# A change to a kernel

A Trainium2 kernel in Tile. Each change is traced through the code before it is run; then its result is given, and at the end why.

## The inputs

From the reference program:

~~~python
D_MODEL = 1024
BATCH = 1
SEQ = 256
DEPTH = 1
SB_WIDTH = D_MODEL // 2
SB_HEAD_DIM = 64
SB_HEADS = SB_WIDTH // SB_HEAD_DIM
SB_BLOCK = 128
HGRN_WIDTH = D_MODEL // 2
HGRN_HEAD_DIM = 128
HGRN_HEADS = HGRN_WIDTH // HGRN_HEAD_DIM
HGRN_CHUNK = 64
N_EXPERTS = 32
TOP_K = 4
D_FF = D_MODEL
SWIGLU_ALPHA = 1.702
SWIGLU_LIMIT = 7.0
EXPERT_BLOCK = 128
DEEPNORM_ALPHA = (2 * DEPTH) ** 0.25
DEEPNORM_BETA = (8 * DEPTH) ** -0.25
LN_EPS = 1e-5
RMS_EPS = 1e-6
IN_SPLITS = (SB_WIDTH, SB_WIDTH, SB_WIDTH, HGRN_WIDTH, HGRN_WIDTH, HGRN_WIDTH, HGRN_WIDTH, D_MODEL, D_MODEL)
IN_WIDTH = sum(IN_SPLITS)
GRID_W = 64
HEAD_DIM = 64
NA_HEADS = D_MODEL // 256
NA_WIDTH = NA_HEADS * HEAD_DIM
NA_KR_MAX = 8
NA_KC = 16
MLA_HEADS = D_MODEL // 128
MLA_NOPE = 64
MLA_ROPE = 32
MLA_V = 64
MLA_Q_RANK = 384
MLA_KV_RANK = 256
MLA_WIDTH = MLA_HEADS * MLA_V
ROPE_THETA = 10000.0
Q_BLOCK = 128
CONV_WIDTH = D_MODEL // 4
CONV_K = 3
D_MIX = NA_WIDTH + MLA_WIDTH + CONV_WIDTH
EPS = 1e-6
def setup_inputs(seed=0):
    out = dict(first_inputs(seed))
    for name, value in second_inputs(seed + 1).items():
        if name != "x":
            out[name + "_2"] = value
    return out
def setup_inputs(seed=0):
    import zlib
    import numpy as np
    out = dict(_drawn_inputs(seed))
    spreads = {}
    factors = {'hgrn_lb_logits': 8.0,
     'hgrn_norm_g': 6.514,
     'router_b': 6.779,
     'expert_b_up': 8.0,
     'expert_b_down': 8.0,
     'norm1_g_2': 3.602,
     'norm2_g_2': 3.8,
     'na_q_g_2': 8.0,
     'na_k_g_2': 8.0,
     'na_rpb_2': 8.0,
     'mla_q_a_g_2': 8.0,
     'mla_kv_a_g_2': 4.115,
     'mla_qn_g_2': 8.0,
     'mla_kn_g_2': 8.0,
     'mla_qr_g_2': 8.0,
     'mla_kr_g_2': 8.0,
     'conv_b_2': 64.0,
     'out_norm_g_2': 3.978}
    for name, (base, spread) in spreads.items():
        noise = np.random.default_rng([zlib.crc32(name.encode()), seed]).standard_normal(out[name].shape)
        drawn = base * np.exp(spread * noise) if base else spread * noise
        out[name] = __import__('jax').numpy.asarray(drawn.astype(out[name].dtype))
    for name, factor in factors.items():
        out[name] = (out[name] * factor).astype(out[name].dtype)
    return out
~~~

## The kernel

This version passes the check below. Parts that the changes do not touch are left out, as marked.

~~~python
import math
from contextlib import ExitStack, contextmanager
import numpy as np
import concourse.bass as bass
import concourse.tile as tile
from concourse import mybir
from concourse._compat import with_exitstack
F32 = mybir.dt.float32
F32R = mybir.dt.float32r
I32 = mybir.dt.int32
AF = mybir.ActivationFunctionType
OP = mybir.AluOpType
PSUM = bass.MemoryType.PSUM
P = 128
T = 256
D = 1024
NW = 6
NW2 = 5
ALPHA = 2.0 ** 0.25
BIG = 1.0e30
NL = 7
NE = 32
CAP = 64
def _const_blocks():
# ... lines 25 to 33 left out
        same = (s >> l) == (t >> l)
# ... lines 35 to 48 left out
    out, at, off = [], {}, 0
    for k, v in b.items():
        v = np.asarray(v, np.float32)
        out.append(v)
        at[k] = (off, v.shape[1])
        off += v.shape[1]
    return np.ascontiguousarray(np.concatenate(out, 1)), at
CONSTS, CAT = _const_blocks()
NSMALL = CAT["smask"][0]
_COLS = [("hng", 4), ("c", 8), ("n1g", 8), ("n2g", 8), ("naq", 1), ("nak", 1), ("qag", 3), ("kvag", 2), ("qcat", 1),
         ("kcat", 1), ("convw", 6), ("convb", 2), ("ong", 8), ("bada", 48), ("l1g", 8), ("l1b", 8)]
# ... lines 60 to 64 left out
def pack_cols(I):
# ... lines 66 to 71 left out
    cols = [c(I["hgrn_norm_g"]), c(I["c_2"]), c(I["norm1_g_2"]), c(I["norm2_g_2"]), rows(nq, nq), rows(nk, nk),
            c(I["mla_q_a_g_2"]), c(I["mla_kv_a_g_2"]), rows(I["mla_qn_g_2"], np.ones(32, np.float32)),
            rows(I["mla_kn_g_2"], np.ones(32, np.float32)), c(I["conv_w_2"]), c(I["conv_b_2"]), c(I["out_norm_g_2"]),
            c(I["b_ada_2"]), c(I["ln1_g"]), c(I["ln1_b"])]
# ... lines 76 to 84 left out
def rsqrt(nc, dst, ms, eps, t, scale=1.0):
    nc.vector.tensor_scalar(t, ms, scale, eps, op0=OP.mult, op1=OP.add)
    nc.scalar.activation(dst, t, AF.Ln)
    nc.scalar.activation(dst, dst, AF.Exp, scale=-0.5)
# ... lines 89 to 91 left out
def split(nc, pool, src, tag, hi_eng="act", lo_eng="dve"):
    hi = pool.tile(list(src.shape), F32R, name=tag + "h")
    lo = pool.tile(list(src.shape), F32R, name=tag + "l")
    split_into(nc, hi, lo, src, hi_eng, lo_eng)
    return hi, lo
def split_into(nc, hi, lo, src, hi_eng="act", lo_eng="dve"):
    if hi_eng == "act":
        nc.scalar.activation(hi, src, AF.Copy)
    elif hi_eng == "dve":
        nc.vector.tensor_copy(hi, src)
    else:
        nc.gpsimd.tensor_copy(hi, src)
    e = nc.vector if lo_eng == "dve" else nc.gpsimd
    e.tensor_tensor(lo, src, hi, op=OP.subtract)
# ... lines 106 to 110 left out
def after(tc, *insts):
    with ExitStack() as ctx:
        for i in insts:
            ctx.enter_context(tc.issue_after(i.ins))
        yield
def setup(ctx, tc, A):
    nc = tc.nc
    E = Env()
    E.nc, E.tc = nc, tc
    E.w2, E.turn = None, 0
    E.w = ctx.enter_context(tc.tile_pool(name="w", bufs=NW))
    E.c = ctx.enter_context(tc.tile_pool(name="c", bufs=1))
    nc.scalar.preload_act_table_set("natural_log_exp_and_others")
    E.ident = E.c.tile([P, P], F32, name="ident")
    nc.sync.dma_start(E.ident, A["consts"][:, 0:P])
    E.cols = E.c.tile([P, NCOL], F32, name="cols")
    nc.sync.dma_start(E.cols, A["cols"])
    return E
def colv(E, name, i=0, n=1, r=slice(None)):
    o = COL[name][0] + i
    return E.cols[r, o:o + n]
# ... lines 132 to 151 left out
def row_bcast(E, pool, src, n, name, **kw):
    t = pool.tile([P, n], F32, name=name, **kw)
    E.nc.sync.dma_start(t, bass.AP(tensor=src.tensor, offset=src.offset, ap=[[0, P], [1, n]]))
    return t
class LayerNorm:
    def __init__(self, E, tm):
        self.E, self.tm = E, tm
# ... lines 159 to 161 left out
            self.E.nc.vector.bn_stats(self.st[:, a, i], h[:, a, i * 256:(i + 1) * 256])
    def scales(self):
        nc, tm = self.E.nc, self.tm
        mv = tm.tile([P, 2, 2], F32, name="lnmv", bufs=1)
        rs = tm.tile([P, 2, 2], F32, name="lnrs", bufs=1)
# ... lines 167 to 177 stand in the diff
        sp2 = ctx.enter_context(tc.tile_pool(name="asp", bufs=2))
        tm = ctx.enter_context(tc.tile_pool(name="atm", bufs=2))
        pp = ctx.enter_context(tc.tile_pool(name="aps", bufs=2, space=PSUM))
        ectx = ctx.enter_context(ExitStack())
        ae = ectx.enter_context(tc.tile_pool(name="ae", bufs=1))
# ... lines 183 to 188 left out
        for c in range(0, 8, 2):
            ps = pp.tile([P, 2, T], F32, name="one")
            for j in range(2):
                for a in range(2):
                    nc.tensor.transpose(ps[:, j, a * P:(a + 1) * P], x[:, a, (c + j) * P:(c + j + 1) * P], E.ident)
            split_into(nc, xTh[:, c:c + 2], xTl[:, c:c + 2], ps)
        def proj_t(col):
            w = wsplit(win[:, col:col + 256])
            ps = pp.tile([P, 2, T], F32, name="pj")
# ... lines 198 to 201 left out
        def proj_n(col):
            w = wsplit(win[:, col:col + 256])
            ps = pp.tile([P, 2, T], F32, name="pj")
# ... lines 205 to 209 left out
        def sigm(e, ps):
            nc.scalar.activation(e, ps, AF.Exp, scale=-1.0)
            nc.vector.tensor_scalar(e, e, 2.0 ** 62, None, op0=OP.min)
            nc.scalar.activation(e, e, AF.Ln, bias=1.0)
            nc.scalar.activation(e, e, AF.Exp, scale=-1.0)
# ... lines 215 to 218 left out
        nc.sync.dma_start(lbr, bass.AP(tensor=A["hgrn_lb_logits"].tensor, offset=A["hgrn_lb_logits"].offset,
# ... lines 220 to 255 left out
        def gate_f(i, ps):
            cs = slice(i * 256, (i + 1) * 256)
            e = tm.tile([P, 2, T], F32, name="sg")
            sigm(e, ps)
            bc = lambda r: r[:, None, cs].to_broadcast([P, 2, 256])
            nc.vector.tensor_tensor(e, e, bc(oml), op=OP.mult)
            nc.vector.tensor_tensor(f[:, :, cs], e, bc(lb), op=OP.add)
            g = tm.tile([P, 2, T], F32, name="g", bufs=1)
            nc.scalar.activation(g, f[:, :, cs], AF.Ln)
            split_into(nc, gh[:, :, cs], gl[:, :, cs], g)
            nc.vector.tensor_scalar(f[:, :, cs], f[:, :, cs], -1.0, 1.0, op0=OP.mult, op1=OP.add)
        def silu_q(i, ps):
            e = tm.tile([P, 2, T], F32, name="sg")
            sigm(e, ps)
            nc.vector.tensor_tensor(qT[:, 2 * i:2 * i + 2], ps, e, op=OP.mult)
        def turn_k():
            for h in range(0, 4, 2):
                ps = pp.tile([P, 2, T], F32, name="one")
                for j in range(2):
                    for a in range(2):
                        nc.tensor.transpose(ps[:, j, a * P:(a + 1) * P], f[:, a, (h + j) * P:(h + j + 1) * P], E.ident)
                nc.scalar.activation(kT[:, h:h + 2], ps, AF.Copy)
        def copy_n(dst, i, ps):
            nc.scalar.activation(dst[:, :, i * 256:(i + 1) * 256], ps, AF.Copy)
        EX, SC, RS = {}, {}, {}
        def hg_e(h):
            hs = slice(h * P, (h + 1) * P)
            ex = ae.tile([P, 8, T], F32, name="ex", bufs=2)
            for a in range(2):
                lv = lev0 if a == 0 else lev1
                for n in range(2):
                    ps = pp.tile([P, 4, P], F32, name="one")
# ... lines 288 to 304 left out
                ps = pp.tile([P, 8, P], F32, name="big")
# ... lines 306 to 313 left out
            ps = pp.tile([P, 512], F32, name="one")
# ... lines 315 to 319 left out
            po = pp.tile([P, 512], F32, name="one")
# ... lines 321 to 326 left out
        def hg_n(h):
            pr = pp.tile([P, 512], F32, name="one")
            nc.tensor.matmul(pr[:, :T], meanm, RS[h], start=True, stop=True)
            rs = tm.tile([P, T], F32, name="rs", bufs=1)
# ... lines 331 to 334 left out
            z = pp.tile([P, 2, 512], F32, name="big")
# ... lines 336 to 350 left out
        def st_l(hp):
            z, s_ = Z[hp], S[hp]
            for hh in range(2):
                nc.tensor.matmul(z[:, hh, 0:384], K["negtri"], s_[:, hh], start=False, stop=False,
                                 skip_group_check=True)
                nc.tensor.matmul(z[:, hh, P:256], negones, s_[:, hh, 256:384], start=False, stop=True,
                                 skip_group_check=True)
            for b in (0, 256):
                nc.vector.tensor_tensor(z[:, :, b:b + P], z[:, :, b:b + P],
                                        K["cap"][:, None, :].to_broadcast([P, 2, P]), op=OP.min)
            nc.scalar.activation(s_, z[:, :, :384], AF.Exp)
        def st_v(hp):
            u = S[hp]
            po = pp.tile([P, 512], F32, name="one")
            for hh in range(2):
                h = 2 * hp + hh
                r = slice(hh * 64, hh * 64 + 64)
                nc.tensor.matmul(po[r, :T], sv[:, 0, h * 64:h * 64 + 64], u[:, hh, 0:256], start=True, stop=False)
                nc.tensor.matmul(po[r, P:T], sv[:, 1, h * 64:h * 64 + 64], u[:, hh, 256:384], start=False, stop=True)
            split_into(nc, osh[:, hp], osl[:, hp], po[:, :T])
        M = Modulation(E, A, (0,), lambda n: tm.tile([P, 512], F32, name=n, tag="sg"))
# ... lines 372 to 385 left out
        nc.scalar.activation(skT[:, 0:2], proj_t(SK), AF.Copy)
# ... lines 387 to 389 left out
        nc.scalar.activation(skT[:, 2:4], proj_t(SK + 256), AF.Copy)
# ... lines 391 to 395 left out
        nc.scalar.activation(sqT[:, 0:2], proj_t(SQ), AF.Copy, scale=0.125)
# ... lines 397 to 399 left out
        nc.scalar.activation(sqT[:, 2:4], proj_t(SQ + 256), AF.Copy, scale=0.125)
# ... lines 401 to 411 left out
        def gate_g(i, ps):
            e = tm.tile([P, 2, T], F32, name="sg")
# ... lines 414 to 416 left out
            split_into(nc, ogh[:, c], ogl[:, c], ohT[:, c])
# ... lines 418 to 429 left out
        ectx.close()
        h1 = open_h1()
        al2 = ctx.enter_context(tc.tile_pool(name="al2", bufs=1))
        def mod_step(n=1):
            for _ in range(n):
                M.step_sum(al2, pp, "one")
# ... lines 436 to 441 left out
        def branch(name, oh, ol, i):
            w = wsplit(A[name][0][:, i * 512:(i + 1) * 512])
            pss = [pp.tile([P, 2, T], F32, name="pj") for _ in range(2)]
# ... lines 445 to 449 left out
        for i in range(2):
            for jj, ps in enumerate(branch("w_branch_sb", osh, osl, i)):
# ... lines 452 to 456 left out
        for i in range(2):
            ee = []
            for jj in range(2):
                e = tm.tile([P, 2, T], F32, name="sg")
                sigm(e, proj_t(GH + (2 * i + jj) * 256))
                ee.append(e)
                mod_step()
            if i == 0:
                x = unit(E, xsrc)
                ln = LayerNorm(E, tm)
            for jj, ps in enumerate(branch("w_branch_hgrn", ogh, ogl, i)):
                c = slice(i * 4 + 2 * jj, i * 4 + 2 * jj + 2)
                nc.vector.tensor_tensor(ee[jj], ps, ee[jj], op=OP.mult)
# ... lines 470 to 480 stand in the diff
                    ts = slice(a * P, (a + 1) * P)
# ... lines 482 to 492 stand in the diff
        ps = pp.tile([P, 2, T], F32, name=tag)
        for j in range(2):
            for a in range(2):
                nc.tensor.transpose(ps[:, j, a * P:(a + 1) * P], src[:, a, (c + j) * P:(c + j + 1) * P], E.ident)
        copy(dst, c, ps)
class Experts:
    def __init__(self, E, A, pool):
        nc = E.nc
        self.E, self.A, self.wup, self.wdn = E, A, A["expert_w_up"][0], A["expert_w_down"][0]
        self.up_u, self.dn_u = {}, {}
# ... lines 503 to 508 stand in the diff
        nc.sync.dma_start(self.bdn, A["expert_b_down"][0])
        rc = pool.tile([P, 2 * P], F32, name="rc")
        o = CAT["slt"][0]
        nc.sync.dma_start(rc[:, :P], A["consts"][:, o:o + P])
        nc.gpsimd.memset(rc[:, P:], 1.0)
# ... lines 514 to 558 stand in the diff
    def bc(t):
# ... lines 560 to 576 stand in the diff
    nc.vector.tensor_tensor(eq, eq, cur, op=OP.mult)
    nc.vector.tensor_tensor(sel, gt, eq, op=OP.add)
    gates, pos = R.gates, R.pos
    ps = pp.tile([P, 3, NE], F32, name="t")
    nc.tensor.matmul(ps[:, 0], X.slt, sel[:, 0], start=True, stop=False)
    nc.tensor.matmul(ps[:, 1], X.ones, sel[:, 0], start=False, stop=False)
    nc.tensor.matmul(ps[:, 1], X.slt, sel[:, 1], start=False, stop=False)
    nc.tensor.matmul(ps[:, 2], X.ones, sel[:, 0], start=False, stop=False)
    nc.tensor.matmul(ps[:, 2], X.ones, sel[:, 1], start=False, stop=True)
    nc.vector.tensor_tensor(gates, lg, bc(m8[:, :, 0:1]), op=OP.subtract)
# ... lines 587 to 590 left out
    nc.vector.tensor_reduce(cnt, gates, op=OP.add, axis=mybir.AxisListType.X)
    nc.vector.reciprocal(cnt, cnt)
    nc.vector.tensor_tensor(gates, gates, bc(cnt), op=OP.mult)
    over = rp.tile([P, 2, NE], F32, name="over")
    mc = rp.tile([P, 1], F32, name="mc")
    flag = rp.tile([P, 1], I32, name="flag")
    nc.vector.scalar_tensor_tensor(pos, ps[:, 0:2], 1.0, sel, op0=OP.add, op1=OP.mult)
    nc.vector.tensor_scalar(pos, pos, -1.0, None, op0=OP.add)
    nc.vector.tensor_reduce(mc, ps[:, 2], op=OP.max, axis=mybir.AxisListType.X)
# ... lines 600 to 610 stand in the diff
    with ExitStack() as ctx:
        b1 = ctx.enter_context(tc.tile_pool(name="b1", bufs=1))
        pp = ctx.enter_context(tc.tile_pool(name="bps", bufs=1, space=PSUM))
        R = Env()
        R.hh = hh = b1.tile([P, 2, D], F32R, name="hh")
        R.hl = hl = b1.tile([P, 2, D], F32R, name="hl")
# ... lines 617 to 625 stand in the diff
                prep_sin(E)
                prep_bias(E, loaded)
        def b_down():
            gT = b1.tile([NE, T], F32, name="gT")
            ps = pp.tile([P, 2, P], F32, name="t")
            for a in range(2):
                nc.tensor.transpose(ps[:NE, a], gates[:, a], E.ident)
            nc.scalar.activation(gT, ps[:NE], AF.Copy)
            for a in range(2):
                for i in range(2):
                    ps = pp.tile([P, 512], F32, name="c")
                    nc.tensor.matmul(ps, gT[:, a * P:(a + 1) * P], X.bdn[:, i * 512:(i + 1) * 512], start=True,
                                     stop=True)
                    c = slice(i * 512, (i + 1) * 512)
# ... lines 640 to 656 stand in the diff
                for j in range(2):
                    cs_ = slice((c + j) * P, (c + j + 1) * P)
                    for a in range(2):
                        for part in (hh, hl):
                            nc.tensor.matmul(ps[:, j], part[:, a, cs_], dm[:, a].rearrange("p e s -> p (e s)"),
                                             start=(n == 0), stop=(n == 7))
                            n += 1
                for j in range(2):
                    g_, b_ = colv(E, "l1g", c + j), colv(E, "l1b", c + j)
                    if j == 0:
                        nc.scalar.activation(xg[:, c + j], ps[:, j], AF.Identity, bias=b_, scale=g_)
                    else:
                        nc.vector.tensor_scalar(xg[:, c + j], ps[:, j], g_, b_, op0=OP.mult, op1=OP.add)
            xgs[g] = xg
            Dm[g] = dg
        def prep_g(g):
            dg = Dm[g]
            for e in range(2):
                ps = pp.tile([P, 2, T], F32, name="t")
                for ee in range(2):
                    for a in range(2):
                        nc.tensor.transpose(ps[:, ee, a * P:(a + 1) * P],
                                            dg[:, a, 2 * e + ee].rearrange("p i s -> p (i s)"), E.ident)
                G = tm.tile([P, 2, T], F32, name="G", bufs=4)
                nc.scalar.activation(G, ps, AF.Copy)
                Gs[4 * g + 2 * e], Gs[4 * g + 2 * e + 1] = G[:, 0], G[:, 1]
        acts = {}
        def up(e):
            xg = xgs[e // 4]
            sl = slice((e % 4) * CAP, (e % 4 + 1) * CAP)
            ps = pp.tile([P, 2, 512], F32, name="up", bufs=2)
            sel_e = E.ident[0:NE, e:e + 1].to_broadcast([NE, CAP])
            for b in range(2):
                for i in range(2):
                    c = slice(b * 1024 + i * 512, b * 1024 + (i + 1) * 512)
                    nc.tensor.matmul(ps[i * 64:(i + 1) * 64, b], sel_e, bup[:, c], start=True, stop=False)
            for k in range(8):
                for b in range(2):
                    for i in range(2):
# ... lines 696 to 702 stand in the diff
            for b in range(2):
                for j in range(2):
                    nc.tensor.transpose(ps[:, 2 * b + j], act[:, b, j * P:(j + 1) * P], E.ident)
            aT = tm.tile([P, 4, P], F32, name="aT")
            nc.scalar.activation(aT, ps, AF.Copy)
            y = pp.tile([P, 512], F32, name="y")
            for c in range(8):
                b, i, j = c // 4, (c // 2) % 2, c % 2
                for oh in range(2):
                    nc.tensor.matmul(y[oh * 64:(oh + 1) * 64], aT[:, 2 * b + j, i * 64:(i + 1) * 64],
                                     dn_u[e][c // 2][:, c % 2, oh * 512:(oh + 1) * 512], start=(c == 0), stop=(c == 7))
            ys = tm.tile([P, 512], F32, name="ys")
            nc.scalar.activation(ys, y, AF.Copy)
            for a in range(2):
                for oh in range(2):
                    r = slice(oh * 64, (oh + 1) * 64)
                    pc = pp.tile([P, 512], F32, name="c", bufs=1)
                    nc.tensor.matmul(pc, Gs[e][r, a * P:(a + 1) * P], ys[r], start=True, stop=True)
# ... lines 721 to 742 stand in the diff
    s = tm.tile(shape, F32, name="sws" + n, bufs=1)
    l = tm.tile(shape, F32, name="swl" + n, bufs=1)
    act = tm.tile(shape, F32, name="act" + n)
    sl = (slice(None),) * (len(shape) - 1)
    nc.vector.tensor_scalar(g, ps[sl + (slice(0, None, 2),)], 7.0, None, op0=OP.min)
    sg = nc.scalar.activation(s, g, AF.Sigmoid, scale=1.702)
    nc.vector.tensor_scalar(l, ps[sl + (slice(1, None, 2),)], 7.0, -7.0, op0=OP.min, op1=OP.max)
# ... lines 750 to 765 stand in the diff
                    w8 = tm.tile([P, NE], F32, name="w8")
                    nc.vector.tensor_scalar(w8, it, at, None, op0=OP.is_equal)
                    nc.vector.tensor_mul(w8, w8, over[:, a])
                    wt = tm.tile([P, 1], F32, name="wt")
                    nc.vector.tensor_reduce(wt, w8, op=OP.add, axis=mybir.AxisListType.X)
                    ups = [pp.tile([P, 2, 512], F32, name="up", bufs=2) for _ in range(2)]
                    for j in range(4):
                        br = tm.tile([1, 512], F32, name="br")
                        nc.sync.dma_start(br, bup[bass.ds(e, 1), j * 512:(j + 1) * 512])
                        nc.tensor.matmul(ups[j // 2][:, j % 2], ones[0:1], br, start=True, stop=False)
                    for k in range(8):
                        for b in range(2):
                            u = tm.tile([P, D], F32, name="ou")
                            nc.sync.dma_start(u, wup[bass.ds(e, 1), k * P:(k + 1) * P, b * D:(b + 1) * D]
                                              .rearrange("o p c -> (o p) c"))
                            for j in range(2):
                                nc.tensor.matmul(ups[b][:, j], hT[:, k, a * P:(a + 1) * P],
                                                 u[:, j * 512:(j + 1) * 512], start=False, stop=(k == 7))
                    aT = tm.tile([P, 8, P], F32, name="oaT")
                    for b in range(2):
                        act = swiglu(nc, tm, ups[b], [P, 2, 256], "o")
                        ps = pp.tile([P, 4, P], F32, name="t")
                        for j in range(4):
                            nc.tensor.transpose(ps[:, j], act[:, j // 2, (j % 2) * P:(j % 2 + 1) * P], E.ident)
                        nc.scalar.activation(aT[:, 4 * b:4 * b + 4], ps, AF.Copy)
                    ys = [pp.tile([P, 512], F32, name=n) for n in ("y", "c")]
                    for c in range(8):
                        u = tm.tile([P, D], F32, name="ou")
                        nc.sync.dma_start(u, wdn[bass.ds(e, 1), c * P:(c + 1) * P, :].rearrange("o p c -> (o p) c"))
                        for j in range(2):
                            nc.tensor.matmul(ys[j], aT[:, c], u[:, j * 512:(j + 1) * 512], start=(c == 0), stop=(c == 7))
                    for j in range(2):
                        d = acc[:, a, j * 512:(j + 1) * 512]
                        nc.vector.scalar_tensor_tensor(d, ys[j], wt, d, op0=OP.mult, op1=OP.add)
def load_late(E, A, tmp):
    nc = E.nc
    o, w = CAT["grp"]
    E.grp = E.late.tile([P, w], F32, name="kgrp")
# ... lines 804 to 808 left out
    nc.sync.dma_start(gr, bass.AP(tensor=A["ropeg"].tensor, offset=A["ropeg"].offset, ap=[[0, P], [32, 2], [1, 32]]))
# ... lines 810 to 814 left out
    E.bias = E.late.tile([P, 2, 4, T], F32, name="nabias")
    z = A["rpbx"]
    for r in range(4):
        src = bass.AP(tensor=z.tensor, offset=z.offset + (3 - r) * 64, ap=[[28 * 64, 64], [7 * 64, 4], [1, T]])
        h = (r % 2) * 64
        nc.sync.dma_start(E.bias[h:h + 64, r // 2], src)
    return inv, gr, pos, ok
def prep_c(E, tmp, loaded):
# ... lines 823 to 830 left out
    E.cs = E.late.tile([P, 2, 2, 16], F32, name="cossin")
# ... lines 832 to 836 left out
    for i, quarter in ((0, 0.25), (1, 0.0)):
        d = E.cs[:, i]
# ... lines 839 to 847 left out
    E.ropeC = E.late.tile([P, 2, 2, 32], F32, name="ropeC")
    E.ropeS = E.late.tile([P, 2, 2, 32], F32, name="ropeS")
# ... lines 850 to 855 left out
def prep_sin(E):
    nc = E.nc
    last = nc.scalar.activation(E.cs, E.cs, AF.Sin)
    for i in range(2):
        for h in range(2):
            hs = slice(16 * h, 16 * h + 16)
            for t, k in ((E.ropeC, 0), (E.ropeS, 1)):
                nc.gpsimd.tensor_tensor(t[:, i, :, hs], t[:, i, :, hs], E.cs[:, k], op=OP.mult)
    return last
def prep_mod(E, A):
    nc = E.nc
    E.mod = E.c.tile([P, 48], F32, name="mod")
    E.cact = E.c.tile([P, 8], F32, name="cact")
    e = E.c.tile([P, 8], F32, name="cacte")
    cv = colv(E, "c", 0, 8)
    nc.scalar.activation(e, cv, AF.Exp, scale=-1.0)
    nc.vector.tensor_scalar(e, e, 2.0 ** 62, None, op0=OP.min)
    nc.scalar.activation(e, e, AF.Ln, bias=1.0)
    nc.scalar.activation(e, e, AF.Exp, scale=-1.0)
    nc.vector.tensor_mul(E.cact, cv, e)
    E.one = E.c.tile([P, 1], F32, name="one1")
    nc.vector.memset(E.one, 1.0)
def prep_bias(E, loaded):
    ok = loaded[3]
    for a in range(2):
        b = E.bias[:, a].rearrange("p h (j w) -> p (h j) w", j=4)
        for i, op in ((0, OP.mult), (1, OP.add)):
            E.nc.gpsimd.tensor_tensor(b, b, ok[:, None, i * 64:(i + 1) * 64].to_broadcast([P, 16, 64]), op=op)
class Modulation:
    def __init__(self, E, A, thirds, rows):
        self.E, self.w, self.rows = E, A["w_ada_2"][0], rows
# ... lines 887 to 892 left out
    def step_sum(self, pool, pp, tag):
        nc, E = self.E.nc, self.E
# ... lines 895 to 898 left out
        if k == 0:
            self.acc = pool.tile([P, 2048], F32, name="moda")
            nc.scalar.activation(self.acc, u, AF.Copy, scale=E.cact[:, 0:1])
        else:
            nc.scalar.activation(u, u, AF.Copy, scale=E.cact[:, k:k + 1])
            nc.gpsimd.tensor_tensor(self.acc, self.acc, u, op=OP.add)
# ... lines 905 to 911 left out
        nc, E = self.E.nc, self.E
# ... lines 913 to 924 left out
        nc, E, j = self.E.nc, self.E, self.j
# ... lines 926 to 929 left out
        ps = pp.tile([P, 4, P], F32, name=tag)
# ... lines 931 to 935 left out
def phase_c(E, A, x1, out, tap):
    nc, tc = E.nc, E.tc
    with ExitStack() as ctx:
# ... lines 939 to 950 left out
        with ExitStack() as ctx2:
            c2 = ctx2.enter_context(tc.tile_pool(name="c2", bufs=1))
            tm = ctx2.enter_context(tc.tile_pool(name="ctm", bufs=2))
            pp = ctx2.enter_context(tc.tile_pool(name="cps", bufs=1, space=PSUM))
            pj_ctx = ctx2.enter_context(ExitStack())
            pj = pj_ctx.enter_context(tc.tile_pool(name="cpj", bufs=3, space=PSUM))
# ... lines 957 to 961 left out
            lng = row_bcast(E, c2, A["ln2_g"], D, "lng")
            lnb = row_bcast(E, c2, A["ln2_b"], D, "lnb")
            ln = LayerNorm(E, tm)
# ... lines 965 to 993 left out
                ps = pj.tile([P, 2, T], F32, name="pj")
# ... lines 995 to 1001 left out
                ps = pj.tile([P, 2, T], F32, name="pj")
# ... lines 1003 to 1009 left out
                    ps = pj.tile([P, 2, T], F32, name="pj")
# ... lines 1011 to 1015 left out
            def bc(r, n):
# ... lines 1017 to 1030 left out
            X = mybir.AxisListType.X
# ... lines 1032 to 1051 left out
            def c_norm():
                ss = tm.tile([P, 3, 2, 3], F32, name="css", bufs=1)
                parts = ((0, 384), (384, 640), (640, 672))
                for i, (c0, c1_) in enumerate(parts):
                    for a in range(2):
                        sq = tm.tile([P, 2, T], F32, name="gsq", bufs=3)
                        n = c1_ - c0
                        nc.scalar.activation(sq.rearrange("p a b -> p (a b)")[:, :n], raw[:, a, c0:c1_], AF.Square,
                                             scale=n ** -0.5, accum_out=ss[:, 0, a, i:i + 1])
# ... lines 1061 to 1070 left out
                    ps = pj.tile([P, 2, T], F32, name="pj")
# ... lines 1072 to 1079 left out
                    ps = pj.tile([P, 4, P], F32, name="pj")
# ... lines 1081 to 1098 left out
                    pq = pj.tile([P, 512], F32, name="pj")
# ... lines 1100 to 1116 left out
            def mix_norm(c, src):
# ... lines 1118 to 1120 left out
                def rest():
                    pm = pp.tile([P, 512], F32, name="t")
                    nc.tensor.matmul(pm[:, :T], E.grp, sq, start=True, stop=True)
                    rs = tm.tile([P, T], F32, name="mrs", bufs=1)
# ... lines 1125 to 1173 left out
            def score(i):
                ps = pp.tile([P, 2, T], F32, name="s", bufs=2)
                if i < 4:
# ... lines 1177 to 1181 left out
                    scale = 1.0
                else:
# ... lines 1184 to 1186 left out
                    s, scale = ps, 96.0 ** -0.5
# ... lines 1188 to 1226 left out
            def open_wacc():
                pj_ctx.close()
                wo = ctx2.enter_context(tc.tile_pool(name="cwo", bufs=1, space=PSUM))
                wacc.extend(wo.tile([P, 2, T], F32, name=f"wo{i}") for i in range(4))
            later = []
            fill = {
                0: conv_a, 1: conv_b,
                2: lambda: head_t(qc.rearrange("p a h d -> p a (h d)"), q3, 96, 8, colv(E, "qcat", r=slice(0, 96)), 96),
                3: lambda: later.extend(conv_c()),
                4: lambda: transpose_rows(E, pj, x1, x1T, "pj", lambda d, c, ps: nc.scalar.activation(d[:, c:c + 2], ps, AF.Copy)),
# ... lines 1237 to 1259 left out
            nc.vector.memset(m1024, 1.0 / D)
# ... lines 1261 to 1276 left out
            for c in range(8):
# ... lines 1278 to 1280 left out
                split_into(nc, hTh[:, c], hTl[:, c], h)
            if tap:
                tap("x2T", x1T)
        with ExitStack() as ctx2:
            c3 = ctx2.enter_context(tc.tile_pool(name="c3", bufs=1))
            tm = ctx2.enter_context(tc.tile_pool(name="dtm", bufs=2))
# ... lines 1287 to 1290 left out
            with tc.tile_pool(name="dps", bufs=2, space=PSUM) as pp:
                for i in range(11):
                    pss = []
                    for base in (0, FF):
# ... lines 1295 to 1300 left out
                        pss.append(ps)
                    s = tm.tile([P, 2, T], F32, name="sg")
                    nc.scalar.activation(s, pss[0], AF.Silu)
                    nc.vector.tensor_tensor(s, s, pss[1], op=OP.mult)
                    split_into(nc, ah[:, 2 * i:2 * i + 2], al[:, 2 * i:2 * i + 2], s)
            with tc.tile_pool(name="eps", bufs=1, space=PSUM) as pp:
# ... lines 1307 to 1315 left out
                o = c3.tile([P, 2, D], F32, name="o")
# ... lines 1317 to 1319 left out
                for a in range(2):
                    for c in range(0, 8, 4):
                        ps = pp.tile([P, 4, P], F32, name="t", bufs=2)
                        for j in range(4):
                            nc.tensor.transpose(ps[:, j], x1T[:, c + j, a * P:(a + 1) * P], E.ident)
                        nc.scalar.activation(o[:, a, c * P:(c + 4) * P], ps.rearrange("p a b -> p (a b)"), AF.Copy)
                    nc.sync.dma_start(out[0, a * P:(a + 1) * P, :], o[:, a])
_SMALL = ("hgrn_norm_g", "c_2", "norm1_g_2", "norm2_g_2", "na_q_g_2", "na_k_g_2", "mla_q_a_g_2", "mla_kv_a_g_2",
          "mla_qn_g_2", "mla_qr_g_2", "mla_kn_g_2", "mla_kr_g_2", "conv_w_2", "conv_b_2", "out_norm_g_2", "b_ada_2",
          "na_rpb_2", "ln1_g", "ln1_b")
_INS = ["x", "w_in", "hgrn_lb_logits", "w_branch_sb", "w_branch_hgrn", "w_out", "ln1_g", "ln1_b", "router_w",
# ... lines 1331 to 1333 left out
def kernel_body(ctx, tc, A, out):
    nc = tc.nc
    E = setup(ctx, tc, A)
    prep_mod(E, A)
    wctx = ExitStack()
# ... lines 1339 to 1350 stand in the diff
        nc.scalar.preload_act_table_set("natural_log_exp_and_others")
    phase_c(E, A, acc, out, None)
def kernel(**inputs):
    import concourse.bacc as bacc
    from concourse.bass_utils import run_bass_kernel_spmd
# ... lines 1356 to 1361 left out
    arrays, A = {}, {}
    for name, a in given.items():
        arrays[f"in_{name}_dram"] = a
        A[name] = nc.dram_tensor(f"in_{name}_dram", a.shape, mybir.dt.from_np(a.dtype), kind="ExternalInput").ap()
    out = nc.dram_tensor("out_0_dram", (1, T, D), F32, kind="ExternalOutput").ap()
# ... lines 1367 to 1370 left out
~~~

## The check

Each version is built for the chip and then run in the instruction-level simulator with its race detector on. The run must end, and the outputs must be finite and agree with the reference within bounds. A version can fail by a data race, a semaphore race, a deadlock, NaN or inf, wrong values, a read of memory that it has not written, or a refusal by the build. The simulator fills memory that was never written with NaN and refuses most reads of bytes that still belong to an earlier tile. Tile gives a tile its slot at its first write; tiles of one tag take their slots in the order in which the code first writes them, while other ready work may be reordered; a deadlock over slots is found when the kernel is built. The race detector takes semaphore waits and drains, with what follows from them, as order. Queue order serves between TensorE's matmuls and transposes, except in the row-tile case below; on another engine it does not order a compute instruction's write after an earlier compute instruction's read, whatever the distance. It also counts as data races, when nothing orders them, two engines on one PSUM bank and 32-partition quadrant, reads included; two matmuls from different row tiles of one tiling mode into one bank and quadrant; and two Pool instructions in which different Q7 cores both read or both write the same 16 partitions, the cores being counted from each operand's start partition. A wait on an engine's compute instruction covers its earlier compute instructions. Most reads of SBUF or PSUM bytes last written under another tensor's name are refused, padding included.

## Change 1, to the kernel above

~~~diff
--- before.py
+++ after.py
@@ -167,11 +167,12 @@
         for a in range(2):
             nc.vector.bn_aggr(mv[:, a], self.st[:, a].rearrange("p a b -> p (a b)"))
         rsqrt(nc, rs[:, 0], mv[:, :, 1], 1e-5, rs[:, 1])
-        self.mu, self.rs = mv[:, :, 0], rs[:, 0]
+        self.mu, self.rs, self.nrs = mv[:, :, 0], rs[:, 0], rs[:, 1]
+        nc.vector.tensor_scalar(self.nrs, self.rs, -1.0, None, op0=OP.mult)
     def normal(self, h, a, c):
         self.E.nc.vector.tensor_scalar(h[:, a, c], h[:, a, c], self.mu[:, a:a + 1], self.rs[:, a:a + 1],
                                        op0=OP.subtract, op1=OP.mult)
-def phase_a(E, A, open_h1, ahead):
+def phase_a(E, A, open_h1, experts):
     nc, tc = E.nc, E.tc
     with ExitStack() as ctx:
         al = ctx.enter_context(tc.tile_pool(name="al", bufs=1))
@@ -470,11 +471,28 @@
                 nc.vector.tensor_add(gs[:, c], gs[:, c], ee[jj])
                 split_into(nc, meh[:, c], mel[:, c], gs[:, c])
         mod_step(8)
+        X = experts()
+        pl = pp.tile([P, T], F32, name="big")
+        X.fold_ln(pp, "one")
+        hTs = {}
+        def h_turn(i):
+            ps = pp.tile([P, 2, T], F32, name="one")
+            for j in range(2):
+                for a in range(2):
+                    nc.tensor.transpose(ps[:, j, a * P:(a + 1) * P], h1[:, a, (2 * i + j) * P:(2 * i + j + 1) * P],
+                                        E.ident)
+            hTs[i] = tm.tile([P, 2, T], F32, name="hTr", tag="sg")
+            nc.scalar.activation(hTs[i], ps, AF.Copy)
+        def h_logit(i):
+            for k in (2 * i, 2 * i + 1):
+                r = slice(32 * (k % 4), 32 * (k % 4) + 32)
+                nc.tensor.matmul(pl[r], X.grw[:, k], hTs[i][:, k % 2], start=(k < 4), stop=(k >= 4),
+                                 tile_position=(0, r.start))
         for i in range(4):
             cs = slice(i * 256, (i + 1) * 256)
             w = wsplit(A["w_out"][0][:, cs])
             if i == 3:
-                ahead()
+                X.load_up(0)
             ps = pp.tile([P, 2, T], F32, name="pj")
             for k in range(8):
                 for a in range(2):
@@ -482,11 +500,23 @@
                     mm3(nc, ps[:, a], (meh[:, k, ts], mel[:, k, ts]), w(k, slice(0, 256)), k + a == 0, k + a == 8)
             nc.vector.scalar_tensor_tensor(h1[:, :, cs], x[:, :, cs], ALPHA, ps, op0=OP.mult, op1=OP.add)
             ln.chunk(h1, i)
+            if i > 1:
+                h_logit(i - 2)
+            if i > 0:
+                h_turn(i - 1)
+        h_logit(2)
+        h_turn(3)
+        h_logit(3)
+        lt = tm.tile([P, T], F32, name="lt", tag="sg")
+        nc.scalar.activation(lt, pl, AF.Copy)
+        ps = pp.tile([P, 2, NE], F32, name="pj")
+        for a in range(2):
+            nc.tensor.matmul(ps[:, a], lt[:, a * P:(a + 1) * P], X.fold, start=(a == 0), stop=(a == 1))
         ln.scales()
-        for i in range(4):
-            for a in range(2):
-                ln.normal(h1, a, slice(i * 256, (i + 1) * 256))
-        return h1
+        X.logits(ps, ln)
+        for a in range(2):
+            ln.normal(h1, a, slice(0, D))
+        return h1, X
 def transpose_rows(E, pp, src, dst, tag, copy):
     nc = E.nc
     for c in range(0, 8, 2):
@@ -503,6 +533,9 @@
         self.rw = pool.tile([P, 8, NE], F32, name="rw")
         nc.sync.dma_start(self.rw, A["router_w"][0].rearrange("(k p) e -> p k e", p=P))
         self.rb = row_bcast(E, pool, A["router_b"], NE, "rb")
+        self.lg = pool.tile([P, 2, NE], F32, name="lg")
+        self.cr = pool.tile([P, 2, NE], F32, name="cr")
+        self.grw = pool.tile([P, 8, NE], F32, name="grw")
         self.bup = pool.tile([NE, 2048], F32, name="bup")
         nc.sync.dma_start(self.bup, A["expert_b_up"][0])
         self.bdn = pool.tile([NE, D], F32, name="bdn")
@@ -514,45 +547,38 @@
         self.slt, self.ones = rc[:, :P], rc[:, P:]
         self.it = pool.tile([P, CAP], F32, name="it")
         nc.gpsimd.iota(self.it, pattern=[[1, CAP]], base=0, channel_multiplier=0, allow_small_or_imprecise_dtypes=True)
+        self.scan = pool.tile([P, 2, NE], F32, name="scan")
+        nc.gpsimd.memset(self.scan, 1.0)
+        nc.gpsimd.memset(self.scan[:, :, 0:1], 0.0)
         self.fold = pool.tile([P, NE], F32, name="fold")
         nc.vector.tensor_reduce(self.fold, E.ident.rearrange("p (g e) -> p e g", g=4), op=OP.add,
                                 axis=mybir.AxisListType.X)
+    def fold_ln(self, pp, tag):
+        nc, E = self.E.nc, self.E
+        nc.vector.tensor_tensor(self.grw, self.rw, colv(E, "l1g", 0, 8)[:, :, None].to_broadcast([P, 8, NE]),
+                                op=OP.mult)
+        ps = pp.tile([P, 2, NE], F32, name=tag)
+        for k in range(8):
+            nc.tensor.matmul(ps[:, 0], self.ones, self.grw[:, k], start=(k == 0), stop=False)
+        for k in range(8):
+            nc.tensor.matmul(ps[:, 1], colv(E, "l1b", k).to_broadcast([P, P]), self.rw[:, k], start=False,
+                             stop=(k == 7))
+        nc.vector.tensor_copy(self.cr[:, 0], ps[:, 0])
+        nc.vector.tensor_add(self.cr[:, 1], ps[:, 1], self.rb)
+    def logits(self, z, ln):
+        nc = self.E.nc
+        for a in range(2):
+            d = self.lg[:, a]
+            nc.vector.scalar_tensor_tensor(d, self.cr[:, 0], ln.mu[:, a:a + 1], z[:, a], op0=OP.mult, op1=OP.subtract)
+            nc.vector.scalar_tensor_tensor(d, d, ln.nrs[:, a:a + 1], self.cr[:, 1], op0=OP.mult, op1=OP.add)
     def load_up(self, e):
         self.up_u[e] = [unit(self.E, self.wup[e, k * P:(k + 1) * P, :]) for k in range(8)]
     def load_dn(self, e):
         self.dn_u[e] = [unit(self.E, self.wdn[e, c * 2 * P:(c + 1) * 2 * P, :].rearrange("(c p) d -> p c d", p=P))
                         for c in range(4)]
-def route(E, A, X, rp, pp, R, h):
+def route(E, X, rp, pp, R):
     nc, tc = E.nc, E.tc
-    lng = row_bcast(E, rp, A["ln1_g"], D, "lng")
-    lnb = row_bcast(E, rp, A["ln1_b"], D, "lnb")
-    for t in (lng, lnb):
-        nc.scalar.activation(t, t, AF.Copy, scale=ALPHA)
-    hT = rp.tile([P, 8, T], F32, name="hT")
-    for c in range(0, 8, 2):
-        ps = pp.tile([P, 2, T], F32, name="gtcy"[c // 2])
-        for j in range(2):
-            for a in range(2):
-                nc.tensor.transpose(ps[:, j, a * P:(a + 1) * P], h[:, a, (c + j) * P:(c + j + 1) * P], E.ident)
-        for j in range(2):
-            g, b = colv(E, "l1g", c + j), colv(E, "l1b", c + j)
-            if j == 0:
-                nc.scalar.activation(hT[:, c + j], ps[:, j], AF.Identity, bias=b, scale=g)
-            else:
-                nc.vector.tensor_scalar(hT[:, c + j], ps[:, j], g, b, op0=OP.mult, op1=OP.add)
-    pl = pp.tile([P, T], F32, name="t")
-    for k in range(8):
-        r = slice(32 * (k % 4), 32 * (k % 4) + 32)
-        nc.tensor.matmul(pl[r], X.rw[:, k], hT[:, k], start=(k < 4), stop=(k >= 4), tile_position=(0, r.start))
-    lt = rp.tile([P, T], F32, name="lt")
-    nc.scalar.activation(lt, pl, AF.Copy)
-    ps = pp.tile([P, 2, NE], F32, name="c")
-    for a in range(2):
-        nc.tensor.matmul(ps[:, a], lt[:, a * P:(a + 1) * P], X.fold, start=(a == 0), stop=(a == 1))
-    lg = rp.tile([P, 2, NE], F32, name="lg")
-    nc.vector.tensor_tensor(lg, ps, X.rb[:, None, :].to_broadcast([P, 2, NE]), op=OP.add)
-    for a in range(2):
-        split_into(nc, R.hh[:, a], R.hl[:, a], h[:, a], lo_eng=("dve", "pool")[a])
+    lg = X.lg
     m8 = rp.tile([P, 2, 8], F32, name="m8")
     for a in range(2):
         nc.vector.max(m8[:, a], lg[:, a])
@@ -560,17 +586,13 @@
         return t.to_broadcast([P, 2, NE])
     gt = rp.tile([P, 2, NE], F32, name="gt")
     eq = rp.tile([P, 2, NE], F32, name="eq")
-    cs = [rp.tile([P, 2, NE], F32, name=f"cs{i}") for i in range(2)]
+    cur = rp.tile([P, 2, NE], F32, name="cur")
     cnt = rp.tile([P, 2, 1], F32, name="cnt")
     nc.vector.tensor_tensor(gt, lg, bc(m8[:, :, 3:4]), op=OP.is_gt)
     nc.vector.tensor_tensor(eq, lg, bc(m8[:, :, 3:4]), op=OP.is_equal)
     nc.vector.tensor_reduce(cnt, gt, op=OP.add, axis=mybir.AxisListType.X)
-    cur, i = eq, 0
-    for sh in (1, 2, 4, 8, 16):
-        n = cs[i]
-        nc.vector.tensor_copy(n[:, :, :sh], cur[:, :, :sh])
-        nc.vector.tensor_tensor(n[:, :, sh:], cur[:, :, sh:], cur[:, :, :NE - sh], op=OP.add)
-        cur, i = n, 1 - i
+    flat = lambda t: t.rearrange("p a e -> p (a e)")
+    nc.vector.tensor_tensor_scan(flat(cur), flat(X.scan), flat(eq), 0.0, op0=OP.mult, op1=OP.add)
     sel = rp.tile([P, 2, NE], F32, name="sel")
     nc.vector.tensor_tensor(cur, cur, bc(cnt), op=OP.add)
     nc.vector.tensor_scalar(cur, cur, 4.0, None, op0=OP.is_le)
@@ -600,11 +622,7 @@
     nc.vector.tensor_scalar(mc, mc, float(CAP), None, op0=OP.is_gt)
     nc.vector.tensor_copy(flag, mc)
     nc.vector.scalar_tensor_tensor(over, pos, float(CAP), gates, op0=OP.is_ge, op1=OP.mult)
-    for a in range(2):
-        e = nc.vector if a == 0 else nc.gpsimd
-        e.tensor_tensor(h[:, a], h[:, a], lng, op=OP.mult)
-        e.tensor_tensor(h[:, a], h[:, a], lnb, op=OP.add)
-    overflow(E, A, rp, pp, hT, over, X.ones, h, flag)
+    R.over, R.flag = over, flag
 def phase_b(E, A, X, acc):
     nc, tc = E.nc, E.tc
     up_u, dn_u, bup, it = X.up_u, X.dn_u, X.bup, X.it
@@ -617,9 +635,23 @@
         R.gates = gates = b1.tile([P, 2, NE], F32, name="gates")
         R.pos = pos = b1.tile([P, 2, NE], F32, name="pos")
         loaded = load_late(E, A, b1)
-        with tc.tile_pool(name="brt", bufs=1) as rp:
-            route(E, A, X, rp, pp, R, acc)
-        tm = ctx.enter_context(tc.tile_pool(name="btm", bufs=2))
+        tx = ctx.enter_context(tc.tile_pool(name="btx", bufs=2))
+        octx = ExitStack()
+        rp = octx.enter_context(tc.tile_pool(name="brt", bufs=1))
+        route(E, X, rp, pp, R)
+        for a in range(2):
+            for i in range(2):
+                c = slice(i * 512, (i + 1) * 512)
+                split_into(nc, hh[:, a, c], hl[:, a, c], acc[:, a, c], lo_eng=("dve", "pool")[i])
+        def scale_acc():
+            lng = row_bcast(E, rp, A["ln1_g"], D, "lng")
+            lnb = row_bcast(E, rp, A["ln1_b"], D, "lnb")
+            for t in (lng, lnb):
+                nc.scalar.activation(t, t, AF.Copy, scale=ALPHA)
+            for a in range(2):
+                e = nc.vector if a == 0 else nc.gpsimd
+                e.tensor_tensor(acc[:, a], acc[:, a], lng, op=OP.mult)
+                e.tensor_tensor(acc[:, a], acc[:, a], lnb, op=OP.add)
         def late():
             with after(tc, *sw_last, last_dg[0]):
                 prep_c(E, b1, loaded)
@@ -640,17 +672,17 @@
                     nc.vector.tensor_tensor(acc[:, a, c], acc[:, a, c], ps, op=OP.add)
         Dm, xgs, Gs, last_dg = {}, {}, {}, []
         def prep_x(g):
-            dm = tm.tile([P, 2, 4, CAP], F32R, name="dm")
+            dm = tx.tile([P, 2, 4, CAP], F32R, name="dm")
             es = slice(4 * g, 4 * g + 4)
             for a in range(2):
                 nc.vector.tensor_tensor(dm[:, a], it[:, None, :].to_broadcast([P, 4, CAP]),
                                         pos[:, a, es, None].to_broadcast([P, 4, CAP]), op=OP.is_equal)
-            dg = tm.tile([P, 2, 4, 2, CAP], F32, name="dg", bufs=1)
+            dg = tx.tile([P, 2, 4, 2, CAP], F32, name="dg", bufs=1)
             for a in range(2):
                 for i in range(2):
                     last_dg[:] = [nc.gpsimd.tensor_tensor(dg[:, a, :, i], dm[:, a].bitcast(F32),
                                             gates[:, a, es, None].to_broadcast([P, 4, CAP]), op=OP.mult)]
-            xg = tm.tile([P, 8, T], F32, name="xg")
+            xg = tx.tile([P, 8, T], F32, name="xg")
             for c in range(0, 8, 2):
                 ps = pp.tile([P, 2, T], F32, name="g" if g else "gtcy"[c // 2])
                 n = 0
@@ -696,7 +728,7 @@
                         c = slice(b * 1024 + i * 512, b * 1024 + (i + 1) * 512)
                         nc.tensor.matmul(ps[i * 64:(i + 1) * 64, b], xg[:, k, sl], up_u[e][k][:, c],
                                          start=False, stop=(k == 7))
-            acts[e] = swiglu(nc, tm, ps, [P, 2, 256])
+            return ps
         def dn(e):
             act = acts.pop(e)
             ps = pp.tile([P, 4, P], F32, name="t")
@@ -721,22 +753,25 @@
                     c = slice(oh * 512, (oh + 1) * 512)
                     nc.vector.tensor_tensor(acc[:, a, c], acc[:, a, c], pc, op=OP.add)
         prep_x(0)
-        for e in range(NE + 1):
+        ps = up(0)
+        scale_acc()
+        overflow(E, A, X, rp, pp, R, acc)
+        octx.close()
+        tm = ctx.enter_context(tc.tile_pool(name="btm", bufs=2))
+        acts[0] = swiglu(nc, tm, ps, [P, 2, 256])
+        prep_g(0)
+        b_down()
+        for e in range(1, NE + 1):
             if e == 2:
                 late()
             if e < NE:
-                if e:
-                    X.load_up(e)
-                up(e)
-                if e == 0:
-                    prep_g(0)
-                    b_down()
+                X.load_up(e)
+                acts[e] = swiglu(nc, tm, up(e), [P, 2, 256])
                 if e % 4 == 1 and e // 4 + 1 < 8:
                     prep_x(e // 4 + 1)
                     prep_g(e // 4 + 1)
-            if e:
-                X.load_dn(e - 1)
-                dn(e - 1)
+            X.load_dn(e - 1)
+            dn(e - 1)
 sw_last = []
 def swiglu(nc, tm, ps, shape, n=""):
     g = tm.tile(shape, F32, name="swg" + n, bufs=1)
@@ -750,16 +785,27 @@
     nc.vector.scalar_tensor_tensor(l, l, 1.0, g, op0=OP.add, op1=OP.mult)
     sw_last[:] = [sg, nc.vector.tensor_mul(act, l, s)]
     return act
-def overflow(E, A, b1, pp, hT, over, ones, acc, flag):
+def overflow(E, A, X, b1, pp, R, acc):
     nc, tc = E.nc, E.tc
     wup, wdn, bup = A["expert_w_up"][0], A["expert_w_down"][0], A["expert_b_up"][0]
     it = b1.tile([P, NE], F32, name="ite")
     nc.gpsimd.iota(it, pattern=[[1, NE]], base=0, channel_multiplier=0, allow_small_or_imprecise_dtypes=True)
     at = b1.tile([P, 1], F32, name="at")
-    nc.vector.memset(at, -1.0)
+    nc.gpsimd.memset(at, -1.0)
+    over, ones = R.over, X.ones
     with ExitStack() as ctx:
         tm = ctx.enter_context(tc.tile_pool(name="otm", bufs=1))
-        with tc.If(nc.values_load(flag[0:1, 0:1], min_val=0, max_val=1) > 0):
+        with tc.If(nc.values_load(R.flag[0:1, 0:1], min_val=0, max_val=1) > 0):
+            idr = tm.tile([P, P], F32R, name="idr")
+            nc.scalar.activation(idr, E.ident, AF.Copy)
+            hT = tm.tile([P, 8, T], F32, name="hT")
+            for k in range(8):
+                ps = pp.tile([P, 2, T], F32, name="g")
+                for a in range(2):
+                    for n, part in enumerate((R.hh, R.hl)):
+                        nc.tensor.matmul(ps[:, 0, a * P:(a + 1) * P], part[:, a, k * P:(k + 1) * P], idr,
+                                         start=(a + n == 0), stop=(a + n == 2))
+                nc.scalar.activation(hT[:, k], ps[:, 0], AF.Identity, bias=colv(E, "l1b", k), scale=colv(E, "l1g", k))
             with tc.For_i(0, NE, 1) as e:
                 nc.vector.tensor_scalar(at, at, 1.0, None, op0=OP.add)
                 for a in range(2):
@@ -1339,12 +1385,12 @@
     X = []
     def open_h1():
         acc = ctx.enter_context(tc.tile_pool(name="h1p", bufs=1, side="right")).tile([P, 2, D], F32, name="acc")
-        X.append(Experts(E, A, wctx.enter_context(tc.tile_pool(name="bc", bufs=1, side="right"))))
+        X.append(wctx.enter_context(tc.tile_pool(name="bc", bufs=1, side="right")))
         E.w2 = wctx.enter_context(tc.tile_pool(name="w2", bufs=NW2, side="right"))
         return acc
-    acc = phase_a(E, A, open_h1, lambda: X[0].load_up(0))
+    acc, X = phase_a(E, A, open_h1, lambda: Experts(E, A, X[0]))
     E.late = ctx.enter_context(tc.tile_pool(name="late", bufs=1))
-    phase_b(E, A, X[0], acc)
+    phase_b(E, A, X, acc)
     wctx.close()
     E.w2 = None
     with tc.issue_after(sw_last[0].ins):
~~~

### Trace

1. The diff, hunk by hunk.
 - `LayerNorm.scales`: adds `nrs` in `rs[:, 1]`.
 - `phase_a`: calls `experts()`; adds `pl` (tag "big"), `fold_ln` (tag "one"), `h_turn`/`h_logit` (tags "one" and "sg"), `lt` ("sg"), a logits tile ("pj"), and whole-row `normal`.
 - `Experts`: new `lg`, `cr`, `grw`, `scan`; new methods `fold_ln` and `logits`.
 - `route`: loses its transposes, logits, splits, scaling and overflow call; the shift-add prefix becomes `tensor_tensor_scan`.
 - `phase_b`: pool `btx` for `dm`, `dg`, `xg`; `brt` lives on in `octx`; the order is now `up(0)`, `scale_acc`, `overflow`, `octx.close()`, `btm`, `swiglu`.
 - `up` returns `ps`.
 - `overflow`: builds `idr` and `hT` inside the If, with `ps` in tag "g".
 - `tile_two_blocks_kernel`: the list `X` holds the pool.

2. Is `nrs` overwritten while `rsqrt` still needs it? `rs[:, 1]` is the temporary `t`, read by the Ln activation. The new write reads `rs[:, 0]`, which `rsqrt` writes, and Tile tracks both accesses. It closes there.

3. Do the raw logits accumulate properly? `h_logit(0)` issues k=0,1 into partitions 0:32 and 32:64 with start, and `h_logit(1)` issues k=2,3 into the other two quadrants with start. `h_logit(2)` and `(3)` add k=4..7. The Trainium skill's PSUM page says `first_mm` clears one bank over the written quadrants only, so the four groups stay apart. `pl` takes one 2-bank "big" slot, and the phase holds 2 + 2 + 4 = 8 banks for "one", "pj" and "big".

4. Do the "sg" tiles cycle? `hTs[0]` is written at i=1 and read at i=2 before `h_turn(1)`. `hTs[2]` is written at i=3 and needs the slot of `hTs[0]`, whose reader already stands earlier. `lt` needs the slot of `hTs[2]`, read by `h_logit(2)`. Every release precedes the request in code.

5. Is the algebra right? `fold_ln` gives `cr[:,0]` = sum of g·w, and `cr[:,1]` = sum of b·w plus `rb`. Its second group starts with start=False on columns whose bits the first start cleared, so it overwrites. `logits` forms mu·cr0 − z, times −rs, plus cr1, which equals rs(z − mu·cr0) + cr1. Each VectorE instruction has at most one PSUM tensor input. The values agree up to rounding.

6. Is the scan right? `scan` is 1 except at column 0 of each half, so the state resets to `eq` at each half's start and otherwise adds. That is an inclusive prefix, as before. `scan` is fully written by two Pool memsets, which Tile orders.

7. Is `X[0]` the pool when the lambda runs? `open_h1` appends it before `experts()` is called, and `X` is rebound only after `phase_a` returns. That resolves.

8. Space in `phase_b` during overflow, bytes per partition: w 49152, w2 40960, acc 8192, bc 16640, btx 4096 + 4096 + 16384 = 24576, brt about 9800, otm 512 + 8192 + 128 + 32 + 2048 + 4096 + 4096 + 8192 = 27296. `hh`, `hl`, `gates`, `pos` and `gT` add 17920, and the printed late tiles about 10000. With constants this is near 206000 of about 212,800. The remaining tiles of `load_late` and `prep_c` are left out, so the exact total cannot be formed, and no refusal follows from it.

9. Is the `hT` built in the If right? For each k, `part[:, a, k*P...]` times `idr` is a transpose, and `hh` and `hl` add into the same columns. Start is set only at a+n = 0. The columns of a=1 find clear bits, overwrite, then add. Gains and biases match the old code. `acc` is split before `scale_acc` changes it.

10. PSUM tags of pool `bps` (bufs=1): "g", "t", "c" and "y" take one bank each, and "up" is `[P, 2, 512]`, two banks, with `bufs=2`. That is 4 + 4 = 8 banks, full. Who holds the "up" slots when `overflow` starts? `ps = up(0)` runs first:
 `ps = pp.tile([P, 2, 512], F32, name="up", bufs=2)`
 Its bias matmuls give it slot 0. Its only readers are in `swiglu(nc, tm, ps, [P, 2, 256])`, which stands after `overflow(...)` and `octx.close()`. So slot 0 is still live at the overflow call.

11. What does `overflow` ask for? Inside the If and loop:
 `ups = [pp.tile([P, 2, 512], F32, name="up", bufs=2) for _ in range(2)]`
 from the same `pp` and tag. j=0 writes `ups[0]` and takes slot 1. j=2 first writes `ups[1]`, which needs a third slot. Could `ups[0]` be released first? No: `for k in range(8): for b in range(2)` accumulates into both, and `swiglu(nc, tm, ups[b], ...)` reads `ups[0]` only after all k. So `ups[1]` can only get slot 0.

12. Could `swiglu` for expert 0 run ahead of the If and free slot 0? Its first instruction writes `g` from `tm`, the pool `btm`, opened after `octx.close()` released `brt` and, within `overflow`, `otm`. `btm` takes over that space, so `g` waits for tiles such as `over` and `at`, which the If's loop reads. The chain is: If needs `ups[1]`, `ups[1]` needs release of `ps`, release needs `swiglu(0)`, and `swiglu(0)` needs the end of the If. Tile also schedules an If as one unit, so nothing after it can be slipped inside.

13. Did the old order have this? There `overflow` ran at the end of `route`, before any `up(e)`, so both slots were free. The cycle is new. It does not depend on whether `flag` is set, since slots are assigned when the kernel is built.

14. Remaining places: `scale_acc` writes `acc` after the splits read it, and after `ln.normal`, all tracked. `prep_x(0)` uses "gtcy", each evacuated to `xg` before `overflow` uses those tags. `load_up(0)` stays at i=3, so the unit count is unchanged.

15. Weighing: the arithmetic, PSUM flags and names close. The slot cycle on "up" is certain on every schedule seen: three live two-bank tiles on two slots, with the one release behind the If. The build is expected to find the deadlock before any simulation.

Verdict before the run: it deadlocks (chance of passing: 7 in 100).

### Result

The version deadlocked.

~~~text
DeadlockException: Deadlock detected!
Tile dg_3380 (needed by I-3381, InstTensorTensor from kernel.py::683) is waiting for a slot of tag 'dg' (without tag= or offset=, a tile's tag is its name) of pool 'btx' (bufs=1); all of that tag's slots are held by dg_2787.
Tile up_2975 (needed by I-2905, BassTileConditionalBlock from kernel.py::798) is waiting for a slot of tag 'up' (without tag= or offset=, a tile's tag is its name) of pool 'bps' (bufs=2); only 1 of that tag's slots is held (by up_2837), but this control-flow block can't start until as many are free as its body uses.
Tile dm_4428 (needed by I-4429, InstTensorTensor from kernel.py::678) is waiting for a slot of tag 'dm' (without tag= or offset=, a tile's tag is its name) of pool 'btx' (bufs=2); all of that tag's slots are held by dm_3377, dm_3929.
Tile u_3450 (needed by I-3451, InstDMACopy from kernel.py::141) is waiting for a slot of tag 'u' (without tag= or offset=, a tile's tag is its name) of pool 'w' (bufs=6); all of that tag's slots are held by u_3315, u_3327, u_3329, u_3444, u_3446, u_3448.
Tile u2_3543 (needed by I-3544, InstDMACopy from kernel.py::141) is waiting for a slot of tag 'u2' (without tag= or offset=, a tile's tag is its name) of pool 'w2' (bufs=5); all of that tag's slots are held by u2_3317, u2_3319, u2_3321, u2_3323, u2_3325.
If the tiles on a line above must be live at the same time, raise bufs= for their tag or give some of them another tag.
  line 1413, in kernel: with tile.TileContext(nc) as tc:
~~~

## Trying a fix

Steps 10 to 12 found this: up_2837 is the tile of `ps = up(0)`, one of two "up" slots, and up_2975 belongs to the overflow block, whose `ups` list needs both. The dg, dm, u and u2 lines are work queued behind it. The repair makes overflow need one slot, keeping `up(0)` ahead.

~~~diff
--- before.py
+++ after.py
@@ -815,20 +815,19 @@
                     wt = tm.tile([P, 1], F32, name="wt")
                     nc.vector.tensor_reduce(wt, w8, op=OP.add, axis=mybir.AxisListType.X)
-                    ups = [pp.tile([P, 2, 512], F32, name="up", bufs=2) for _ in range(2)]
-                    for j in range(4):
-                        br = tm.tile([1, 512], F32, name="br")
-                        nc.sync.dma_start(br, bup[bass.ds(e, 1), j * 512:(j + 1) * 512])
-                        nc.tensor.matmul(ups[j // 2][:, j % 2], ones[0:1], br, start=True, stop=False)
-                    for k in range(8):
-                        for b in range(2):
+                    pu = pp.tile([P, 2, 512], F32, name="up", bufs=2)
+                    aT = tm.tile([P, 8, P], F32, name="oaT")
+                    for b in range(2):
+                        for j in range(2):
+                            br = tm.tile([1, 512], F32, name="br")
+                            nc.sync.dma_start(br, bup[bass.ds(e, 1), b * D + j * 512:b * D + (j + 1) * 512])
+                            nc.tensor.matmul(pu[:, j], ones[0:1], br, start=True, stop=False)
+                        for k in range(8):
                             u = tm.tile([P, D], F32, name="ou")
                             nc.sync.dma_start(u, wup[bass.ds(e, 1), k * P:(k + 1) * P, b * D:(b + 1) * D]
                                               .rearrange("o p c -> (o p) c"))
                             for j in range(2):
-                                nc.tensor.matmul(ups[b][:, j], hT[:, k, a * P:(a + 1) * P],
+                                nc.tensor.matmul(pu[:, j], hT[:, k, a * P:(a + 1) * P],
                                                  u[:, j * 512:(j + 1) * 512], start=False, stop=(k == 7))
-                    aT = tm.tile([P, 8, P], F32, name="oaT")
-                    for b in range(2):
-                        act = swiglu(nc, tm, ups[b], [P, 2, 256], "o")
+                        act = swiglu(nc, tm, pu, [P, 2, 256], "o")
                         ps = pp.tile([P, 4, P], F32, name="t")
                         for j in range(4):
~~~

Each row half `a` now has a single "up" tile live, refilled for b=1 after `swiglu` has read b=0, which Tile tracks. With `up(0)` holding one slot, the other suffices. Columns, weights and bias slices are those of before, and no tile is added. The loop unrolls two such tiles over `a`; if the block's need were counted as tiles capped at bufs rather than as live ones, the deadlock would remain. A fault hidden behind the build is the other risk. Chance of passing: 66 in 100.

The patched version deadlocked.

~~~text
DeadlockException: Deadlock detected!
Tile dg_3378 (needed by I-3379, InstTensorTensor from kernel.py::683) is waiting for a slot of tag 'dg' (without tag= or offset=, a tile's tag is its name) of pool 'btx' (bufs=1); all of that tag's slots are held by dg_2787.
Tile up_2975 (needed by I-2905, BassTileConditionalBlock from kernel.py::798) is waiting for a slot of tag 'up' (without tag= or offset=, a tile's tag is its name) of pool 'bps' (bufs=2); only 1 of that tag's slots is held (by up_2837), but this control-flow block can't start until as many are free as its body uses.
Tile dm_4426 (needed by I-4427, InstTensorTensor from kernel.py::678) is waiting for a slot of tag 'dm' (without tag= or offset=, a tile's tag is its name) of pool 'btx' (bufs=2); all of that tag's slots are held by dm_3375, dm_3927.
[cut]
~~~

### A second try, on top of the first

The cause stands and the patch fell short: up_2975 is still refused with only up_2837 holding a slot. The first try left one `pp.tile` call for "up" inside `for a in range(2)`, a Python loop that unrolls, so the body of the If still makes two tiles of that tag. They follow one another, but the message asks for as many free slots as the body uses; the refusal fits a count of two, although only one tile need be live. One slot is free, and the other is released only by `swiglu` for expert 0, behind the If. The dg and dm lines again wait downstream; the rest is cut. The repair must give the body exactly one "up" tile: made once per pass of `For_i`, before the loop over `a`, and refilled for every `a` and `b`.

~~~diff
--- before.py
+++ after.py
@@ -809,4 +809,5 @@
             with tc.For_i(0, NE, 1) as e:
                 nc.vector.tensor_scalar(at, at, 1.0, None, op0=OP.add)
+                pu = pp.tile([P, 2, 512], F32, name="up", bufs=2)
                 for a in range(2):
                     w8 = tm.tile([P, NE], F32, name="w8")
@@ -815,5 +816,4 @@
                     wt = tm.tile([P, 1], F32, name="wt")
                     nc.vector.tensor_reduce(wt, w8, op=OP.add, axis=mybir.AxisListType.X)
-                    pu = pp.tile([P, 2, 512], F32, name="up", bufs=2)
                     aT = tm.tile([P, 8, P], F32, name="oaT")
                     for b in range(2):
~~~

The body now makes one "up" tile, so the one free slot is enough however the block counts. Each of the four refills starts with bias matmuls that overwrite both banks, and Tile makes them wait for the previous `swiglu` to finish reading. The tags "g", "t", "y" and "c" are held by nothing that waits for the If. What remains is a fault that the deadlock hid, such as a race or wrong values in the folded router logits. Chance of passing: 80 in 100.

The patched version passed the check.

The pass confirms that one "up" tile in the If's body suffices. The first try's "the other suffices" was false: one tile live at a time still meant two made. The patch cures the fault for the check, keeps `up(0)` ahead, and gives up overlap inside `overflow`: each refill waits for the previous `swiglu` to read the tile. Whether the If's body ran is not shown, so its reordered arithmetic is not proven. The patched version was not run on a chip.

## Why change 1 failed

The message gives the deciding rule: a control-flow block "can't start until as many are free as its body uses". The first try's run bears out that the body's tiles count even when they need not be live together: one tile for each unrolled `a` still asked for two slots. The count is capped at the tag's `bufs`: the body that passed makes four "t" tiles, and that tag has one slot.

In the passing kernel `route` called `overflow` before any `up(e)`, so both slots were free.

On a chip. The build stops while the instructions are being ordered, so no program exists and nothing reaches a chip.

The trace in hindsight. The verdict was right. Steps 10 to 12 decided it: the slots that the body wants, with the release behind the If.

Step 11 is false in mechanism: "j=0 writes `ups[0]` and takes slot 1". The block never starts and takes no slot; it waits for two free ones before its body. Step 15's "three live two-bank tiles" is likewise not the count that decides: after the first try, tiles used one after the other were refused as well.

Step 12's space edge rests on `btm` being opened after `octx.close()` released `brt`, not on the total that step 8 itself could not form because late tiles are left out; the messages fit it but do not name it. The eight banks of step 10 recount correctly. The result settles the "up" cycle; the arithmetic of steps 3, 5 and 6 is left to the later pass, and that of step 9 is not shown by it, since the If's body may not have run.

To carry over. When a call with an If is moved between a tile's write and its last read, count the slots of each tag that the If's body uses, up to the tag's `bufs` and with the tiles of unrolled loops included even when they need not be live together, against those still held, and check whether the release depends on work placed after the block.
